# A change to a kernel

A Trainium2 kernel in Tile. Each change is traced through the code before it is run; then its result is given, and at the end why.

## The inputs

From the reference program:

~~~python
D_MODEL = 1024
BATCH = 1
SEQ = 128
DEPTH = 2
DEC_BATCH = 1
DEC_SEQ = 256
PAST_LEN = 128
GRID_W = 64
ROPE_BASE = 10000.0
CONV_W = 512
CONV_K = 31
DIFF_HEADS = 4
DIFF_HD = 64
DIFF_W = DIFF_HEADS * 2 * DIFF_HD
MLA_HEADS = 8
MLA_NOPE = 64
MLA_ROPE = 32
MLA_QK = MLA_NOPE + MLA_ROPE
MLA_V = 64
MLA_Q_RANK = 384
MLA_KV_RANK = 256
MLA_W = MLA_HEADS * MLA_V
N_BRANCH = 3
D_FF = 4 * D_MODEL
IN_COLS = 2 * CONV_W + 3 * DIFF_W + MLA_Q_RANK + MLA_KV_RANK + MLA_ROPE + N_BRANCH * D_MODEL
Q_BLOCK = 128
EPS = 1e-6
kernel_name = 'hybrid_diffusion_conformer_diffattn_mla_step'
_first_inputs = setup_inputs
_narrow_inputs = setup_inputs
~~~

The reference program's inputs, by name, type and shape:

~~~text
x_prompt: float32 [1, 128, 1024]
x_sample: float32 [1, 256, 1024]
cache_diff_k: float32 [1, 2, 128, 4, 128]
cache_diff_v: float32 [1, 2, 128, 4, 128]
cache_mla_ckv: float32 [1, 2, 128, 256]
cache_mla_kpe: float32 [1, 2, 128, 32]
c: float32 [1, 1024]
c_ctx: float32 [1024]
mod_w: float32 [2, 1024, 6144]
mod_b: float32 [2, 6144]
norm1_g: float32 [2, 1024]
w_in: float32 [2, 1024, 6304]
conv_dw: float32 [2, 31, 512]
conv_b: float32 [2, 512]
conv_norm_g: float32 [2, 512]
w_conv_out: float32 [2, 512, 1024]
diff_q_norm: float32 [2, 64]
diff_k_norm: float32 [2, 64]
diff_lambda: float32 [2, 4, 64]
diff_subln: float32 [2, 128]
w_diff_out: float32 [2, 512, 1024]
mla_q_a_norm: float32 [2, 384]
mla_kv_a_norm: float32 [2, 256]
w_uq: float32 [2, 384, 768]
w_ukv: float32 [2, 256, 1024]
mla_q_norm: float32 [2, 96]
mla_k_norm: float32 [2, 96]
w_mla_out: float32 [2, 512, 1024]
w_out: float32 [2, 1024, 1024]
norm2_g: float32 [2, 1024]
w_up: float32 [2, 1024, 4096]
w_down: float32 [2, 4096, 1024]
~~~

## The kernel

This version passes the check below. Parts that the changes do not touch are left out, as marked.

~~~python
import math
from contextlib import ExitStack
import numpy as np
import concourse.bacc as bacc
import concourse.bass as bass
import concourse.tile as tile
from concourse import mybir
from concourse.bass_utils import run_bass_kernel_spmd
from concourse.masks import make_identity
F32 = mybir.dt.float32
F32R = mybir.dt.float32r
I32 = mybir.dt.int32
BF16 = mybir.dt.bfloat16
AF = mybir.ActivationFunctionType
ALU = mybir.AluOpType
AX = mybir.AxisListType
PSUM = bass.MemoryType.PSUM
P = 128
D = 1024
KD = 8
L = 2
NP = 128
NS = 256
T = NP + NS
NT = 3
NK = 512
CB = 4
CK = 31
PAD = 15
UW = PAD + NP + PAD + NS + PAD
ZW = UW - 2 * PAD
ZSEG = ((0, 0, NP), (NP + PAD, NP, NS))
ZTOK = (0, NP + PAD, 2 * NP + PAD)
DH = 4
MH = 8
FB = 32
EPS = 1e-6
GRID_W = 64
SEGS = ((0, NP, 0), (NP, T, 1))
PV = {}
_o = 0
for _n, _w in (("n1", 8), ("n2", 8), ("modb", 48), ("cb", CB), ("cg", CB), ("dw", CB * CK),
               ("qa", 3), ("kva", 2), ("dq", 1), ("sub", 1), ("mq", 1), ("mk", 1)):
    PV[_n] = (_o, _o + _w)
    _o += _w
PVW = _o
ROW = {}
_o = 0
for _n, _w in (("dq", 64), ("dk", 64), ("mqt", 32), ("mkt", 32), ("lam", 256)):
    ROW[_n] = (_o, _o + _w)
    _o += _w
ROWW = _o
RT = {"dc": (0, 64), "dsn": (64, 128), "mc": (128, 160), "msn": (160, 192)}
RTW = 192
AB = 3
MODS = ((0, 1), (2, 5), (3, 4))
def weight_pieces():
    out = []
    def add(key, name, l, nkb, cols, per):
        for i, k0 in enumerate(range(0, nkb, per)):
            out.append(((l, *key, i), name, l, range(k0, min(k0 + per, nkb)), cols))
    def r(a, n):
        return list(range(a, a + n))
    def mod(l, s):
        for p in range(KD):
            add(("mod", s, p), "mod_w", l, KD, r(1024 * MODS[s][0] + P * p, P) + r(1024 * MODS[s][1] + P * p, P), 4)
    mod(0, 0)
    for l in range(L):
        for i in range(1 if l == 0 else AB):
            add(("u", i), "w_in", l, KD, r(512 + P * i, P) + r(P * i, P), 4)
        for c in range(2):
            for i in range(3):
                add(("qkv", i, c), "w_in", l, KD, r(1024 + 512 * i + 256 * c, 256), 4)
        add(("c", 0), "w_in", l, KD, r(2560, 256), 4)
        add(("c", 1), "w_in", l, KD, r(2816, 256), 4)
        add(("c", 2), "w_in", l, KD, r(3072, 160), 4)
        for i in range(1 if l == 0 else AB, 4):
            add(("u", i), "w_in", l, KD, r(512 + P * i, P) + r(P * i, P), 4)
        for g in range(2):
            add(("uq", g), "w_uq", l, 3, r(384 * g, 384), 2)
            add(("ukv", g), "w_ukv", l, 2, r(512 * g, 512), 2)
            for i in range(4):
                add(("g", 1 + g, i), "w_in", l, KD, r(3232 + 1024 * (1 + g) + 256 * i, 256), 4)
            for i in range(4):
                n, w = (("od", "w_diff_out"), ("om", "w_mla_out"))[g]
                add((n, i), w, l, 4, r(256 * i, 256), 4)
        if l == 0:
            mod(0, 2)
            mod(0, 1)
        for i in range(4):
            add(("g", 0, i), "w_in", l, KD, r(3232 + 256 * i, 256), 4)
            add(("oc", i), "w_conv_out", l, 4, r(256 * i, 256), 4)
        for i in range(4):
            add(("wo", i), "w_out", l, KD, r(256 * i, 256), 4)
        for f in range(2):
            for i in range(8):
                add(("up", f, i), "w_up", l, KD, r(2048 * f + 256 * i, 256), 4)
            for i in range(4):
                for j, k0 in enumerate(range(16 * f, 16 * f + 16, 4)):
                    out.append(((l, "dn", f, i, j), "w_down", l, range(k0, k0 + 4), r(256 * i, 256)))
    return out
PIECES = weight_pieces()
WOFF = {}
# ... lines 104 to 107 left out
WLEN = _o
PIECE = 1024
W = {"qT": 12, "kT": 20, "s0": 4, "s": 5, "t": 4, "od": 8, "mq": 10, "mk": 10, "ms": 7.5, "mt": 1.7, "bc": 8}
ENGINES = {mybir.EngineType.PE, mybir.EngineType.Activation, mybir.EngineType.DVE}
SLOT = {"z": 400, "tmp": 400, "tmpA": 400, "x": 388}
AHEAD = 400
SLOTS = {"h": 16, "z": 5, "ot": 3, "o": 12, "cq": 10, "G": 16, "tmp": 3, "tmpA": 2, "e": 3, "eT": 2, "x": 16}
PBANKS = {"mm": 3, "sc": 2, "tw": 1, "ta": 1, "av": 1}
TE = T + 2
class Body:
    def __init__(self, ctx, tc, t):
        self.tc, self.nc, self.t = tc, tc.nc, t
        self.V, self.A, self.E = self.nc.vector, self.nc.scalar, self.nc.tensor
        self.ctx = ctx
        self.n = 0
        self.todo, self.flags, self.pre = [], set(), {}
        self.cp = ctx.enter_context(tc.tile_pool(name="cp", bufs=1))
        self.wp = ctx.enter_context(tc.tile_pool(name="wp", bufs=1))
        self.hp = ctx.enter_context(tc.tile_pool(name="hp", bufs=1))
        self.dp = ctx.enter_context(tc.tile_pool(name="dp", bufs=1, space=bass.MemoryType.DRAM))
        self.ps = ctx.enter_context(tc.tile_pool(name="ps", bufs=1, space=PSUM))
    def nm(self, s):
        self.n += 1
        return f"{s}_{self.n}"
    def tl(self, pool, shape, tag, bufs=1, dt=F32):
        return pool.tile(shape, dt, tag=tag, name=self.nm(tag), bufs=bufs)
    def slot(self, tag, w=T, dt=F32):
        t = (self.xp if tag == "x" else self.hp).tile([P, SLOT.get(tag, T)], dt, tag=tag, name=self.nm(tag), bufs=SLOTS[tag])
        return t[:, :w]
    def psum(self, tag):
        return self.ps.tile([P, 512], F32, tag=tag, name=self.nm(tag),
                            bufs=PBANKS[tag])
    def raw(self, key, pool=None):
        off, nk, nc_ = WOFF[key]
        w = self.tl(pool or self.wp, [P, PIECE], "wr", 8 if pool else 4)
        with self.tc.high_priority(AHEAD):
            self.nc.sync.dma_start(
                out=w[:, : nk * nc_],
                in_=self.t["wts"][off : off + P * nk * nc_].rearrange("(p n) -> p n", p=P),
            )
        return w, nk, nc_
    def piece(self, key):
        if key in self.pre:
            return self.pre.pop(key)
        return self.split(self.raw(key))
    def split(self, raw):
        w, nk, nc_ = raw
        n = nk * nc_
        hi = self.tl(self.wp, [P, PIECE], "wh", 4, F32R)
        lo = self.tl(self.wp, [P, PIECE], "wl", 3, F32R)
        with self.tc.high_priority(AHEAD):
            self.A.copy(hi[:, :n], w[:, :n])
            self.V.tensor_tensor(lo[:, :n], w[:, :n], hi[:, :n].bitcast(F32), ALU.subtract)
        return (hi[:, :n].rearrange("p (k c) -> p k c", k=nk),
                lo[:, :n].rearrange("p (k c) -> p k c", k=nk))
    def passes(self, ps, ah, al, bh, bl, start, stop):
        self.E.matmul(ps, ah, bh, start=start, stop=False)
        self.E.matmul(ps, ah, bl, start=False, stop=False)
        self.E.matmul(ps, al, bh, start=False, stop=stop)
    def fm(self, pss, keys, act, n=T, cols=((0, P), (P, 2 * P)), first=True, last=True, k_outer=False):
        k0, nk = 0, len(act)
        for key in keys:
# ... lines 170 to 174 left out
            for j, k in jk:
                c = slice(*cols[j])
                ah, al = act[k0 + k]
                self.passes(pss[j][: cols[j][1] - cols[j][0], :n], hi[:, k, c], lo[:, k, c], ah, al,
                            first and k0 + k == 0, last and k0 + k == nk - 1)
                yield 1
            k0 += kn
    def tm(self, pss, n, keys, acts):
        k0, nk = 0, len(acts[0])
        for key in keys:
            hi, lo = self.piece(key)
            kn = hi.shape[1]
            for ps, act in zip(pss, acts):
                for k in range(kn):
                    ah, al = act[k0 + k]
                    self.passes(ps[:, :n], ah, al, hi[:, k, :], lo[:, k, :], k0 + k == 0, k0 + k == nk - 1)
                    yield n / T
            k0 += kn
    def after(self, n, f):
        self.todo.append([n, f])
    def tick(self, w):
        for e in self.todo:
            e[0] -= w
        while self.todo and self.todo[0][0] <= 0:
            self.todo.pop(0)[1]()
    def weave(self, main, *sides):
        st = [[g, 0, None] for g in sides]
        def step(e):
            if e[2] and e[2] not in self.flags:
                return False
            d = next(e[0], StopIteration)
            if d is StopIteration:
                st.remove(e)
            else:
                e[2] = d if isinstance(d, str) else None
                e[1] = 0 if e[2] else e[1] + d
            return True
        for w in main:
            if isinstance(w, str):
                while w not in self.flags:
                    assert any([step(e) for e in list(st)]), (w, [e[2] for e in st])
                continue
            self.tick(w)
            for e in list(st):
                e[1] -= w
                while e in st and e[1] <= 0 and step(e):
                    pass
                e[1] = max(e[1], 0) if e[2] else e[1]
        while st:
            assert any([step(e) for e in list(st)]), [e[2] for e in st]
        self.tick(1 << 20)
    @staticmethod
    def finish(g):
        try:
            while True:
                next(g)
        except StopIteration as e:
            return e.value
    @staticmethod
    def tok(act, tt):
        s = slice(tt * P, tt * P + P)
        return [(h[:, s], l[:, s]) for h, l in act]
    def rsqrt(self, v, n):
        V = self.V
        h = self.tl(self.hp, [P, 48], "nwh", 2, I32)[:, :n]
        y = self.tl(self.hp, [P, 48], "nwy", 4)[:, :n]
        a = self.tl(self.hp, [P, 48], "nwa", 2)[:, :n]
        V.tensor_scalar(h, v.bitcast(I32), 1, None, op0=ALU.logical_shift_right)
        V.tensor_scalar(y.bitcast(I32), h, -1, 0x5F3759DF, op0=ALU.mult, op1=ALU.add)
        for _ in range(3):
            V.tensor_tensor(a, y, y, ALU.mult)
            V.scalar_tensor_tensor(a, a, -0.5, v, ALU.mult, ALU.mult)
            V.scalar_tensor_tensor(y, a, 1.5, y, ALU.add, ALU.mult)
        return y
    def rstd_bc(self, acc, toks):
        V = self.V
        st = self.psum("tw")
        for i, o in enumerate(toks):
            self.E.matmul(st[:, i : i + 1], acc[:, o : o + P], self.ones[:, :1], start=True, stop=True)
        v = self.tl(self.hp, [P, 4], "nwv", 2)
        V.tensor_scalar(v[:, :NT], st[:, :NT], EPS, None, op0=ALU.add)
        y = self.rsqrt(v[:, :NT], NT)
        dg = self.slot("tmp")
        for i in range(NT):
            V.tensor_scalar(dg[:, i * P : (i + 1) * P], self.ident, y[:, i : i + 1], None, op0=ALU.mult)
        yield W["bc"]
        bc = self.psum("tw")
        self.E.matmul(bc[:, :T], self.ones, dg, start=True, stop=True)
        yield 1
        return bc
    def square_acc(self, acc, src, scale, first, w=T, tag="tmp"):
        if first:
            self.A.activation(acc[:, :w], src, AF.Square, scale=scale)
        else:
            s = self.slot(tag, ZW)
            self.A.activation(s[:, :w], src, AF.Square, scale=scale)
            self.V.tensor_tensor(acc[:, :w], acc[:, :w], s[:, :w], ALU.add)
    def hl(self, tag="h", w=T):
        return self.slot(tag, w, F32R), self.slot(tag, w, F32R)
    def mod_unit(self, l, s, p, pool=None):
        V, E = self.V, self.E
        ps = self.psum("mm")
        for h in range(2):
            w, _, n = self.raw((l, "mod", s, p, h), pool)
            for j in range(4):
                E.matmul(ps[32 * j : 32 * j + 32, :256], self.cond[:, 4 * h + j, :], w[:, j * 256 : j * 256 + 256],
                         start=h == 0, stop=h == 1, tile_position=(0, 32 * j))
        m = self.tl(pool, [P, 256], "m", 5) if pool else self.slot("tmpA", 256)
        self.A.copy(m, ps[:, :256])
        def rest():
            pt = self.psum("tw")
            for i in range(2):
                E.matmul(pt[:, 2 * i : 2 * i + 2], m[:, i * P : i * P + P], self.sel, start=True, stop=True)
            for i in range(2):
                b = 8 * MODS[s][i] + p
                V.tensor_scalar(self.modT[l][:, b, :], pt[:, 2 * i : 2 * i + 2],
                                self.pv[l][:, PV["modb"][0] + b : PV["modb"][0] + b + 1], None, op0=ALU.add)
        if pool:
            return rest
        self.after(4, rest)
    def mod_block(self, l, b):
        V = self.V
        w = self.tl(self.xp, [P, D], "wm", 2)
        with self.tc.high_priority(AHEAD):
            self.nc.sync.dma_start(out=w, in_=self.t["modwT"][l - 1, b * P : b * P + P, :])
        for c in range(2):
            j = self.tl(self.xp, [P, D], "wj", 1, BF16)
            V.scalar_tensor_tensor(j, w, 1.0, self.srow[:, c, :], ALU.mult, ALU.mult,
                                   accum_out=self.modT[l][:, b, c : c + 1])
        V.tensor_scalar(self.modT[l][:, b, :], self.modT[l][:, b, :],
                        self.pv[l][:, PV["modb"][0] + b : PV["modb"][0] + b + 1], None, op0=ALU.add)
    def scale_vec(self, l, blk, gname):
        a = self.tl(self.cp, [P, KD, 2], "scv", 2)
        g = self.pv[l][:, PV[gname][0] : PV[gname][1]]
        self.V.scalar_tensor_tensor(a, self.modT[l][:, blk : blk + KD, :], 1.0,
                                    g.unsqueeze(2).to_broadcast([P, KD, 2]), ALU.add, ALU.mult)
        return a
    def norm_consts(self, l, gname, sh, sc):
        self.na = self.scale_vec(l, sc, gname)
        self.nb = self.modT[l][:, sh : sh + KD, :]
    def ahead(self, b):
        V, A = self.V, self.A
        t = self.slot("tmp", TE)
        for s, e, c in SEGS:
            V.tensor_scalar(t[:, s:e], self.x[b][:, s:e], self.na[:, b, c : c + 1], None, op0=ALU.mult)
        V.tensor_copy(t[:, T:TE], self.nb[:, b, :])
        hi, lo = self.hl("x", TE)
        A.copy(hi, t)
        V.tensor_tensor(lo, t, hi.bitcast(F32), ALU.subtract)
        return hi, lo
    def norm_block(self, b, bc):
        g = self.norm_steps(b, bc)
        next(g)
        return next(g)
    def norm_steps(self, b, bc):
        hi, lo = self.hl()
        t = self.slot("tmpA")
        for s, e, c in SEGS:
            self.V.scalar_tensor_tensor(t[:, s:e], self.x[b][:, s:e], self.na[:, b, c : c + 1],
                                        bc[:, s:e], ALU.mult, ALU.mult)
            self.A.activation(hi[:, s:e], t[:, s:e], AF.Identity, bias=self.nb[:, b, c : c + 1], scale=1.0)
        yield
        for s, e, c in SEGS:
            self.V.scalar_tensor_tensor(lo[:, s:e], t[:, s:e], self.nb[:, b, c : c + 1], hi[:, s:e].bitcast(F32),
                                        ALU.add, ALU.subtract)
        yield hi, lo
    def rstd_sb(self, ahead=AHEAD):
        r = self.slot("G")
        with self.tc.high_priority(ahead):
            bc = self.finish(self.rstd_bc(self.acc, (0, P, 2 * P)))
            self.A.copy(r, bc[:, :T])
        return r
    def g_tile(self):
        return self.slot("G")
    def residual(self, l, ps, b, gate, ahead, sq):
        x = self.x[b]
        for s, e, c in SEGS:
            self.V.scalar_tensor_tensor(x[:, s:e], ps[:, s:e], self.modT[l][:, gate + b, c : c + 1],
                                        x[:, s:e], ALU.mult, ALU.add)
        if ahead:
            self.ah.append(self.ahead(b))
        if sq:
            if b == 0:
                self.acc = self.slot("z", ZW)
            self.square_acc(self.acc, x, 1.0 / 32.0, b == 0)
    def setup(self):
        nc, t, V = self.nc, self.t, self.V
        sp = ExitStack()
        self.sp = sp.enter_context(self.tc.tile_pool(name="sp", bufs=1))
        self.sp_close = sp.close
        craw = self.tl(self.cp, [P, KD, 2], "craw")
        self.cond = self.tl(self.cp, [P, KD, 32], "cond")
        th = self.tl(self.cp, [P, KD, 2], "cth")
        with self.tc.high_priority(1 << 16):
            nc.scalar.dma_start(out=craw, in_=t["cond"])
            V.memset(self.cond, 0.0)
            self.A.activation(th, craw, AF.Tanh, scale=0.5)
            V.tensor_scalar(th, th, 0.5, 0.5, op0=ALU.mult, op1=ALU.add)
            V.tensor_tensor(self.cond[:, :, 0:2], th, craw, ALU.mult)
        self.pv, self.modT = [], []
        for l in range(L):
            pv = self.tl(self.cp, [P, PVW], f"pv{l}")
            nc.gpsimd.dma_start(out=pv, in_=t["pv"][l])
            self.pv.append(pv)
            self.modT.append(self.tl(self.cp, [P, 48, 2], f"modT{l}"))
        self.x = [self.slot("G") for _ in range(KD)]
        self.xd = self.dp.tile([P, KD, T], F32, name="xd")
        self.ident = self.tl(self.cp, [P, P], "ident")
        make_identity(nc, self.ident)
        self.sel = self.tl(self.cp, [P, 2], "sel")
        V.tensor_reduce(self.sel, self.ident.rearrange("p (j c) -> p c j", j=4)[:, 0:2, :], AX.X, ALU.add)
        self.ones = self.tl(self.cp, [P, P], "ones")
        V.memset(self.ones, 1.0)
        self.rt = self.tl(self.cp, [P, 2, RTW], "rt")
        nc.gpsimd.dma_start(out=self.rt, in_=t["rope"])
        self.u = self.tl(self.cp, [P, CB, UW], "u")
        V.memset(self.u, 0.0)
    def cond_rows(self):
        self.srow = self.tl(self.xp, [P, 2, D], "srow")
        self.nc.gpsimd.dma_start(out=self.srow, in_=self.t["condrow"].partition_broadcast(P))
        for c in range(2):
            for i in range(0, D, 256):
                th = self.slot("tmp", 256)
                v = self.srow[:, c, i : i + 256]
                self.A.activation(th, v, AF.Tanh, scale=0.5)
                self.V.tensor_scalar(th, th, 0.5, 0.5, op0=ALU.mult, op1=ALU.add)
                self.V.tensor_tensor(v, th, v, ALU.mult)
    def layer_consts(self, l):
        V, nc = self.V, self.nc
        row = self.tl(self.cp, [P, ROWW], "row")
        nc.gpsimd.dma_start(out=row, in_=self.t["row"][l].partition_broadcast(P))
        self.rowt = row
        def r(n):
            return row[:, ROW[n][0] : ROW[n][1]]
        def fold(cn, sn, gain, w):
            c = self.rt[:, :, RT[cn][0] : RT[cn][1]]
            s = self.rt[:, :, RT[sn][0] : RT[sn][1]]
            cg = self.tl(self.cp, [P, 2, w], "cg" + gain)
            sg = self.tl(self.cp, [P, 2, w], "sg" + gain)
            g = r(gain)
            V.tensor_tensor(cg, c, g.unsqueeze(1).to_broadcast([P, 2, w]), ALU.mult)
            q = w // 4
            g4 = g.rearrange("p (a h j) -> p a h j", a=2, h=2)
# ... lines 418 to 426 left out
        lp = r("lam").rearrange("p (f d) -> p f d", f=4)
        pr = self.tl(self.cp, [P, 2, 64], "lpr")
        V.tensor_tensor(pr, lp[:, 0:4:2, :], lp[:, 1:4:2, :], ALU.mult)
        s = self.tl(self.cp, [P, 2], "lsum")
        V.tensor_reduce(s, pr, AX.X, ALU.add)
        self.A.activation(s, s, AF.Exp)
        li = 0.8 - 0.6 * math.exp(-0.3 * l)
        self.neglam = self.tl(self.cp, [P, 1], "neglam")
        V.tensor_tensor(self.neglam, s[:, 1:2], s[:, 0:1], ALU.subtract)
        V.tensor_scalar(self.neglam, self.neglam, -li, None, op0=ALU.add)
        self.sub = self.tl(self.cp, [P, 1], "sub")
        a, b = PV["sub"]
        V.tensor_scalar(self.sub, self.pv[l][:, a:b], 1.0 - li, None, op0=ALU.mult)
        self.dw = self.tl(self.cp, [P, CB * CK], "dwh")
        a, b = PV["dw"]
        V.tensor_scalar(self.dw, self.pv[l][:, a:b], 0.5, None, op0=ALU.mult)
        self.cgh = self.tl(self.cp, [P, CB], "cgh")
        a, b = PV["cg"]
        V.tensor_scalar(self.cgh, self.pv[l][:, a:b], 0.5, None, op0=ALU.mult)
    def rope(self, x, tab, n, w):
        V = self.V
        cg, sg = tab
        q = w // 4
        def half(a, k):
            return a.rearrange("p n (a h j) -> p n a h j", a=2, h=2)[:, :, :, k, :]
        for i in range(2):
            tm = self.slot("tmp", n * w).rearrange("p (n w) -> p n w", n=n)
            for h in range(2):
                V.tensor_tensor(half(tm, h), half(x[:, i], 1 - h),
                                sg[:, i, :].rearrange("p (a h j) -> p a h j", a=2, h=2)[:, :, h, :]
                                .unsqueeze(1).to_broadcast([P, n, 2, q]), ALU.mult)
            V.tensor_tensor(x[:, i], x[:, i], cg[:, i, :].unsqueeze(1).to_broadcast([P, n, w]), ALU.mult)
            V.tensor_tensor(x[:, i], x[:, i], tm, ALU.add)
    def sumsq(self, dst, src, scale, n, d, tag="tmp"):
        s = self.slot(tag, ZW)[:, : n * d].rearrange("p (n d) -> p n d", d=d)
        self.A.activation(s, src, AF.Square, scale=scale)
        self.V.tensor_reduce(dst, s, AX.X, ALU.add)
    def qkv(self, l, h, c):
        V, A, t = self.V, self.A, self.t
        d = self.d[c]
        v = self.tl(self.ap, [P, 4, 256], "v", 3)
        cs = slice(256 * c, 256 * c + 256)
        self.nc.gpsimd.dma_start(out=v[:, 3, :], in_=t["cv"][l][:, cs])
        d["v"] = v
        for i in range(3):
# ... lines 472 to 494 left out
            else:
                xf = xs.rearrange("p t (n d) -> p (t n) d", d=64)
                V.tensor_tensor(xf, xf, y.unsqueeze(2).to_broadcast([P, NT * 4, 64]), ALU.mult)
                dk = self.rowt[:, ROW["dk"][0] : ROW["dk"][1]]
                V.tensor_tensor(x4[:, 0], x4[:, 0], dk.unsqueeze(1).to_broadcast([P, 4, 64]), ALU.mult)
                self.nc.scalar.dma_start(out=t["nk"][l][:, cs], in_=xs[:, 0, :])
                self.rope(x4[:, 1:3], self.tab["dk"], 4, 64)
            d["qk"[i]] = xs
            self.flags.add(f"{'qk'[i]}{c}")
    def qkv_T(self, l, c):
        A, E = self.A, self.E
        d = self.d[c]
        for i in range(2):
# ... lines 508 to 515 left out
            for hh in range(2):
                pt = self.psum("tw")
                for j in range(NT):
                    E.transpose(pt[:, j * P : j * P + P], xs[:, j, hh * P : hh * P + P], self.ident)
                if i == 0:
                    a, b = PV["dq"]
                    A.activation(dst[:, hh, 0:P], pt[:, 0:P], AF.Identity, scale=self.pv[l][:, a:b])
                    A.copy(dst[:, hh, P:T], pt[:, P:T])
                else:
                    A.copy(dst[:, hh, 0:T], pt[:, :T])
                yield 2
        self.flags.add(f"kT{c}")
    def cproj(self, l, h):
        V, A = self.V, self.A
# ... lines 530 to 532 left out
        for i in range(3):
# ... lines 534 to 536 left out
            for j, ps in enumerate(pss):
                b = 2 * i + j
                if b < 3:
                    hi = self.slot("cq", T, F32R)
                    lo = self.slot("cq", T, F32R)
                    g = self.pv[l][:, PV["qa"][0] + b : PV["qa"][0] + b + 1]
                    A.activation(hi, ps[:, :T], AF.Identity, scale=g)
                    V.scalar_tensor_tensor(lo, ps[:, :T], g, hi.bitcast(F32), ALU.mult, ALU.subtract)
# ... lines 545 to 555 left out
    def cproj_norms(self, l):
        V, A, E, t = self.V, self.A, self.E, self.t
# ... lines 558 to 560 left out
        for i in range(NT):
            E.matmul(st[:, i : i + 1], self.accq[:, i * P : i * P + P], self.ones[:, :1], start=True, stop=True)
        self.cqe = self.tl(self.ap, [P, NT], "cqe", 1)
        V.tensor_scalar(self.cqe, st[:, :NT], EPS, EPS, op0=ALU.add, op1=ALU.mult)
# ... lines 565 to 567 left out
        cc = self.slot("tmp", 256).rearrange("p (b t) -> p b t", b=2)
        self.nc.sync.dma_start(out=cc, in_=t["cckvT"][l])
        ch = self.tl(self.ap, [P, 2, P], "cch", 1, F32R)
        cl = self.tl(self.ap, [P, 2, P], "ccl", 1, F32R)
# ... lines 572 to 575 left out
        for b in range(2):
            x = self.hold[b]
            g = self.pv[l][:, PV["kva"][0] + b : PV["kva"][0] + b + 1]
            V.scalar_tensor_tensor(x, x, g, bc[:, :T], ALU.mult, ALU.mult)
            self.nc.scalar.dma_start(out=t["nckv"][l][:, b, :], in_=x[:, 0:P])
# ... lines 581 to 585 left out
        yield 4
        pt = self.psum("tw")
        for i in range(NT):
            E.transpose(pt[:, i * P : i * P + 96], self.kx[0:96, i * P : i * P + P], self.ident[0:96, 0:96])
        kss = self.tl(self.ap, [P, 4], "kss", 1)
        pe = self.tl(self.ap, [P, 4, 32], "pe", 1)
        self.nc.sync.dma_start(out=pe[:, 3, :], in_=t["cpe"][l])
        V.tensor_copy(pe[:, 0:3, :], pt[:, :T].rearrange("p (t d) -> p t d", t=NT)[:, :, 64:96])
        self.nc.scalar.dma_start(out=t["npe"][l], in_=pe[:, 0, :])
        sq = self.slot("tmp", P).rearrange("p (t d) -> p t d", t=4)
        V.tensor_tensor(sq, pe, pe, ALU.mult)
        V.tensor_reduce(kss, sq, AX.X, ALU.add)
        V.tensor_scalar(kss, kss, 1.0 / 96.0, EPS, op0=ALU.mult, op1=ALU.add)
        mkt = self.rowt[:, ROW["mkt"][0] : ROW["mkt"][1]]
# ... lines 600 to 602 left out
        V.tensor_copy(pg[:, 1:3, :], pe[:, 1:3, :])
        self.rope(pg[:, 1:3, :].unsqueeze(2), self.tab["mkt"], 1, 32)
        self.kpe, self.kss = pg, kss
        self.flags.add("ckv")
    def softmax2(self, q, k, tt, k0, n, scale, s1):
        V, A, E = self.V, self.A, self.E
        nm = self.tl(self.ap, [P, 2], "nm", 4)
        qs = slice(tt * P, tt * P + P)
        ks = slice(k0, k0 + n)
        if n <= 256 and q[0].shape[0] > 64:
            sc = self.psum("sc")
            parts = [sc[:, c * n : c * n + n] for c in range(2)]
            for c in range(2):
                E.matmul(parts[c], q[c][:, qs], k[c][:, ks], start=True, stop=True)
            V.tensor_reduce(nm, sc[:, : 2 * n].rearrange("p (c k) -> p c k", c=2), AX.X, ALU.max, negate=True)
        else:
            parts = []
            for c in range(2):
                sc = self.psum("sc")
                E.matmul(sc[:, :n], q[c][:, qs], k[c][:, ks], start=True, stop=True)
                V.tensor_reduce(nm[:, c : c + 1], sc[:, :n], AX.X, ALU.max, negate=True)
                parts.append(sc[:, :n])
        V.tensor_tensor(nm, nm, scale, ALU.mult)
# ... lines 626 to 632 left out
    def weightsT(self, e, n):
        pt = self.psum("ta")
        for j in range(0, n, P):
            self.E.transpose(pt[:, j : j + P], e[:, j : j + P], self.ident)
        eT = self.slot("eT")
        self.A.copy(eT[:, :n], pt[:, :n])
        return eT
    def to_fm(self, o, gain):
        V, A, E = self.V, self.A, self.E
        pt = self.psum("ta")
        for tt in range(NT):
            E.transpose(pt[:, tt * P : tt * P + P], o[:, tt, :], self.ident)
        hi = self.slot("o", T, F32R)
        lo = self.slot("o", T, F32R)
        if gain is None:
            A.copy(hi, pt[:, :T])
            V.tensor_tensor(lo, pt[:, :T], hi.bitcast(F32), ALU.subtract)
        else:
            A.activation(hi, pt[:, :T], AF.Identity, scale=gain)
            V.scalar_tensor_tensor(lo, pt[:, :T], gain, hi.bitcast(F32), ALU.mult, ALU.subtract)
        return hi, lo
    def diff_attention(self, c):
        V, A, E = self.V, self.A, self.E
# ... lines 656 to 658 left out
        o = [self.slot("ot").rearrange("p (t e) -> p t e", t=NT) for _ in range(2)]
        units = [(tt, hd) for tt in range(NT) for hd in range(2)]
        st, av = {}, None
        def scores(tt, hd):
# ... lines 663 to 705 left out
    def mla_q(self, l, g):
        V, A = self.V, self.A
# ... lines 708 to 728 left out
    def mla_kv(self, l, g):
        V, A = self.V, self.A
# ... lines 731 to 734 left out
        for pr in range(2):
# ... lines 736 to 753 left out
            k8 = kr.rearrange("p i n d -> p (i n) d")
            V.tensor_tensor(k8[:, :, 0:64], k8[:, :, 0:64], y.unsqueeze(2).to_broadcast([P, 8, 64]), ALU.mult)
            V.tensor_tensor(kr[:, :, :, 64:96], self.kpe[:, 2 * pr : 2 * pr + 2, :].unsqueeze(2).to_broadcast([P, 2, 4, 32]),
                            y.rearrange("p (i n) -> p i n", i=2).unsqueeze(3).to_broadcast([P, 2, 4, 32]), ALU.mult)
            ks.append(kr)
        self.m[g].update(ks=ks, vm=vm)
        self.flags.add(f"mk{g}")
    def mla_T(self, l, g):
        A, E = self.A, self.E
# ... lines 763 to 768 left out
        for hh in range(4):
            pt = self.psum("tw")
            for tt in range(NT):
                E.transpose(pt[0:96, tt * P : tt * P + P], m["x4"][:, tt, hh, :], self.ident)
            A.activation(qs[hh // 2][0:96, hh % 2, :], pt[0:96, :T], AF.Identity,
                         scale=self.pv[l][0:96, PV["mq"][0] : PV["mq"][1]])
            if hh < 3:
                yield 2
# ... lines 777 to 780 left out
        for pr in range(2):
            kT = self.tl(self.ap, [P, 2, NK], "kT", 3)
            for i in range(2):
                hh = 2 * pr + i
                pt = self.psum("tw")
                for tt in range(4):
                    E.transpose(pt[0:96, tt * P : tt * P + P], m["ks"][tt // 2][:, tt % 2, hh, :], self.ident)
                A.activation(kT[0:96, i, :], pt[0:96, :], AF.Identity,
                             scale=self.pv[l][0:96, PV["mk"][0] : PV["mk"][1]])
                yield 2
            m["pairs"].append((qs[pr], kT))
        self.flags.add(f"mkT{g}")
    def mla_attention(self, g):
        V, A, E = self.V, self.A, self.E
        yield f"mkT{g}"
        pairs, vm, qsc = (self.m[g][n] for n in ("pairs", "vm", "qsc"))
        for pr, (qT, kT) in enumerate(pairs):
            o = self.slot("ot").rearrange("p (t e) -> p t e", t=NT)
            for tt in range(NT):
# ... lines 800 to 816 left out
                V.tensor_tensor(o[:, tt, :].rearrange("p (h e) -> p h e", h=2),
                                av[:, :P].rearrange("p (h e) -> p h e", h=2),
                                r.unsqueeze(2).to_broadcast([P, 2, 64]), ALU.mult)
            yield 2
            if g == 1:
# ... lines 822 to 826 left out
    def conv_in(self, l, b, act, rstd=None):
        V, A = self.V, self.A
# ... lines 829 to 835 left out
        else:
            bias = self.tl(self.cp, [P, 4], "ubias")
            V.tensor_scalar(bias[:, 0:2], pg[:, T:TE], 0.5, None, op0=ALU.mult)
            V.tensor_tensor(th, pg[:, :T], rstd, ALU.mult)
# ... lines 840 to 852 left out
    def conv(self, l):
        z = [self.slot("z", ZW) for _ in range(CB)]
        cb = PV["cb"][0]
        acc = self.slot("z", ZW)
        for b in range(CB):
            self.V.tensor_scalar(z[b], self.u[:, b, 0:ZW], self.dw[:, b * CK : b * CK + 1],
                                 self.pv[l][:, cb + b : cb + b + 1], op0=ALU.mult, op1=ALU.add)
            for k in range(1, CK):
                self.V.scalar_tensor_tensor(z[b], self.u[:, b, k : k + ZW],
                                            self.dw[:, b * CK + k : b * CK + k + 1], z[b], ALU.mult, ALU.add)
            self.square_acc(acc, z[b], 512 ** -0.5, b == 0, ZW, "tmpA")
        self.z, self.zacc = z, acc
    def conv_norm(self):
        V, A = self.V, self.A
# ... lines 867 to 883 left out
    def gate(self, l, br, i, h):
        out = []
        pss = [self.psum("mm") for _ in range(2)]
        yield from self.fm(pss, [(l, "g", br, i, 0), (l, "g", br, i, 1)], h)
        for ps in pss:
            g = self.g_tile()
            self.A.activation(g, ps[:, :T], AF.Tanh, scale=0.5)
            out.append(g)
        return out
    def branch_out(self, l, key, i, o, gate, m):
        V = self.V
        tag = "sc" if key == "oc" else "mm"
        pss = [self.psum(tag) for _ in range(2)]
        yield from self.fm(pss, [(l, key, i, 0)], o)
        for j, ps in enumerate(pss):
            g = gate[j]
            V.scalar_tensor_tensor(g, g, 1.0, ps[:, :T], ALU.add, ALU.mult)
            if m is not None:
                V.tensor_tensor(m[2 * i + j], m[2 * i + j], g, ALU.add)
    def first_norm(self):
        V, m = self.V, self.modT[0]
        na = self.na = self.tl(self.cp, [P, KD, 2], "na0")
        self.nb = m[:, 0:KD, :]
        h, rests, steps = [None] * KD, [], {}
        def rest(b):
            rests[b]()
            g = PV["n1"][0] + b
            V.tensor_scalar(na[:, b, :], m[:, 8 + b, :], 1.0, self.pv[0][:, g : g + 1], op0=ALU.add, op1=ALU.mult)
        def norm(*bs):
            for b in bs:
                if b >= 0:
                    steps[b] = self.norm_steps(b, r)
                    next(steps[b])
                else:
                    h[~b] = next(steps[~b])
        def conv(n):
            for _ in range(n):
                next(cv)
        cv = self.conv_in(0, 0, h)
        with self.tc.manual_schedule(engines=ENGINES):
            for b in range(KD):
                if b == 2:
                    self.acc = self.slot("z", ZW)
                    for k in range(KD):
                        with self.tc.high_priority(AHEAD):
                            self.nc.sync.dma_start(out=self.x[k], in_=self.t["xT"][:, k, :])
                        self.square_acc(self.acc, self.x[k], 1.0 / 32.0, k == 0)
                if b == 5:
# ... lines 932 to 956 left out
    def mixers(self, l):
# ... lines 958 to 967 left out
        self.ap = ap.enter_context(self.tc.tile_pool(name=f"ap{l}", bufs=1))
# ... lines 969 to 975 left out
        self.xp = self.xs.enter_context(self.tc.tile_pool(name=f"xp{l}", bufs=1))
        if l + 1 < L:
            self.cond_rows()
        self.norm_consts(l, "n2", 24, 32)
        self.x, out, self.ah = [], [], []
        for i in range(4):
            gc = yield from self.gate(l, 0, i, h)
            yield from self.branch_out(l, "oc", i, self.oc, gc, m)
            for b in (2 * i, 2 * i + 1):
                hi, lo = self.hl()
                self.A.activation(hi, m[b], AF.Copy, scale=0.5)
                self.V.scalar_tensor_tensor(lo, m[b], 0.5, hi.bitcast(F32), ALU.mult, ALU.subtract)
                out.append((hi, lo))
                x = self.slot("G")
                self.nc.gpsimd.dma_start(out=x, in_=self.t["xT"][:, b, :] if l == 0 else self.xd[:, b, :])
                self.x.append(x)
        for i in range(4):
            pss = [self.psum("sc" if i % 2 else "mm") for _ in range(2)]
            yield from self.fm(pss, [(l, "wo", i, 0), (l, "wo", i, 1)], out)
            for j, ps in enumerate(pss):
                self.residual(l, ps, 2 * i + j, 16, True, True)
    def dense(self, l, h, m):
        units = [(s, p) for s in (2, 1) for p in range(KD)] if l == 0 else []
        def unit(n):
            for _ in range(n):
                if units:
                    self.mod_unit(0, *units.pop(0))
                    yield 4
        yield from self.qkv(l, h, 0)
        yield from self.qkv(l, h, 1)
        yield from self.cproj(l, h)
        todo = list(range(1 if l == 0 else AB, CB))
        yield from self.conv_in(l, todo.pop(0), h)
        yield from unit(1)
        yield from self.mla_q(l, 0)
        for b in todo:
            yield from self.conv_in(l, b, h)
            yield from unit(1)
        if l == 0:
            yield from self.mla_kv(l, 0)
        for i in range(4):
            m += yield from self.gate(l, 1, i, h)
            yield from unit(1)
            if l > 0 and i == 0:
                yield from self.mla_kv(l, 0)
            if i == (1 if l == 0 else 2):
                yield from self.mla_q(l, 1)
            if i == (2 if l == 0 else 3):
                yield from self.mla_kv(l, 1)
        yield "od1"
        for i in range(4):
            yield from self.branch_out(l, "od", i, self.od, m[2 * i : 2 * i + 2], None)
            yield from unit(1)
        self.flags.add("od")
        gm = []
        for i in range(4):
            gm += yield from self.gate(l, 2, i, h)
            yield from unit(1)
        yield "om1"
        self.conv(l)
        for i in range(4):
            yield from self.branch_out(l, "om", i, self.om, gm[2 * i : 2 * i + 2], m)
            if i == 0:
                self.flags.add("z")
            yield from unit(1)
        yield from unit(len(units))
        yield "oc"
    def chains(self, l):
        for c in range(2):
            yield from self.qkv_T(l, c)
        yield from self.cproj_norms(l)
        for g in range(2):
            yield from self.mla_T(l, g)
        yield from self.conv_norm()
    def attention(self):
        for c in range(2):
            yield from self.diff_attention(c)
        for g in range(2):
            yield from self.mla_attention(g)
    def mlp(self, l):
        V, A = self.V, self.A
        rstd = self.rstd_sb()
        act = self.ah
        last = l + 1 == L
        todo = [] if last else [*range(16), *range(24, 40), *range(16, 24), *range(40, 48)]
        def mod(n):
            for _ in range(n):
                if todo:
                    self.mod_block(l + 1, todo.pop(0))
        for f in range(2):
            fs = []
            for i in range(8):
                pss = [self.psum("sc" if i % 2 else "mm") for _ in range(2)]
                yield from self.fm(pss, [(l, "up", f, i, 0), (l, "up", f, i, 1)], act, TE)
                for ps in pss:
                    r = self.slot("tmp", TE)
                    V.tensor_copy(r[:, T:TE], ps[:, T:TE])
                    V.tensor_tensor(r[:, :T], ps[:, :T], rstd, ALU.mult)
                    for s, e, c in SEGS:
                        A.activation(r[:, s:e], r[:, s:e], AF.Relu, bias=r[:, T + c : T + c + 1])
                    A.activation(r[:, :T], r[:, :T], AF.Square)
                    hi, lo = self.slot("h", T, F32R), self.slot("o" if len(fs) < 12 else "cq", T, F32R)
                    A.copy(hi, r[:, :T])
                    V.tensor_tensor(lo, r[:, :T], hi.bitcast(F32), ALU.subtract)
                    fs.append((hi, lo))
                mod(1)
            if f == 1 and not last:
                self.norm_consts(l + 1, "n1", 0, 8)
                self.ah = []
            for i in range(4):
                pp = [self.psum("mm" if i % 2 == 0 else "sc") for _ in range(2)]
                yield from self.fm(pp, [(l, "dn", f, i, j) for j in range(4)], fs)
                for j in range(2):
                    b = 2 * i + j
                    with self.tc.high_priority(2000):
                        self.residual(l, pp[j], b, 40, *[f == 1 and not last] * 2)
                    if f == 1:
                        dst = self.t["yT"] if last else self.xd
                        self.nc.scalar.dma_start(out=dst[:, b, :], in_=self.x[b])
                    mod(2)
    def run(self):
        self.setup()
        for l in range(L):
            if l > 0:
                self.layer_consts(l)
            self.finish(self.mixers(l))
            self.finish(self.mlp(l))
        self.xs.close()
def blocks(a, n):
    return np.ascontiguousarray(np.moveaxis(a.reshape(*a.shape[:-1], n, P), -1, 0))
def rope_tables():
    out = np.zeros((P, 2, RTW), np.float32)
    tok = np.arange(NS)
    pos = np.stack([tok // GRID_W, tok % GRID_W], 1).astype(np.float32)
    for w, cn, sn in ((64, "dc", "dsn"), (32, "mc", "msn")):
        half = w // 2
        inv = np.float32(10000.0) ** (-np.arange(0, half, 2, dtype=np.float32) / np.float32(half))
        ang = pos[:, :, None] * inv
        c, s = np.cos(ang), np.sin(ang)
        cc = np.stack([c, c], 2).reshape(NS, w)
        ss = np.stack([-s, s], 2).reshape(NS, w)
        for n, v in ((cn, cc), (sn, ss)):
            out[:, :, RT[n][0] : RT[n][1]] = v.reshape(2, P, w).transpose(1, 0, 2)
    return out
def arrays(i):
    f = {k: np.asarray(v) for k, v in i.items()}
    a = {}
    wts = np.empty(WLEN, np.float32)
    for key, name, l, kb, cols in PIECES:
        off, nk, nc_ = WOFF[key]
        w = f[name][l][kb[0] * P : (kb[-1] + 1) * P, :]
        c = np.asarray(cols)
        cuts = np.split(c, np.where(np.diff(c) != 1)[0] + 1)
        w = np.concatenate([w[:, q[0] : q[-1] + 1] for q in cuts], 1)
        wts[off : off + P * nk * nc_] = w.reshape(nk, P, nc_).transpose(1, 0, 2).reshape(-1)
    a["wts"] = wts
    x = np.concatenate([f["x_prompt"][0], f["x_sample"][0]], 0)
    a["xT"] = np.ascontiguousarray(x.reshape(T, KD, P).transpose(2, 1, 0))
    cond = np.stack([f["c_ctx"], f["c"][0]], 0)
    a["condrow"] = np.ascontiguousarray(cond)
    a["modwT"] = np.ascontiguousarray(f["mod_w"][1:].transpose(0, 2, 1))
    a["cond"] = np.ascontiguousarray(cond.reshape(2, KD, P).transpose(2, 1, 0))
    pv = np.ones((L, P, PVW), np.float32)
    row = np.empty((L, ROWW), np.float32)
    for l in range(L):
        def put(n, v):
            pv[l, : v.shape[0], PV[n][0] : PV[n][1]] = v
        put("n1", blocks(f["norm1_g"][l], KD))
        put("n2", blocks(f["norm2_g"][l], KD))
        put("modb", blocks(f["mod_b"][l], 48))
        put("cb", blocks(f["conv_b"][l], CB))
        put("cg", blocks(f["conv_norm_g"][l], CB))
        put("dw", f["conv_dw"][l].reshape(CK, CB, P).transpose(2, 1, 0).reshape(P, CB * CK))
        put("qa", blocks(f["mla_q_a_norm"][l], 3))
        put("kva", blocks(f["mla_kv_a_norm"][l], 2))
        put("dq", np.concatenate([f["diff_q_norm"][l]] * 2)[:, None])
        put("sub", f["diff_subln"][l][:, None])
        put("mq", f["mla_q_norm"][l][:64, None])
        put("mk", f["mla_k_norm"][l][:64, None])
        for n, v in (("dq", f["diff_q_norm"][l]), ("dk", f["diff_k_norm"][l]),
                     ("mqt", f["mla_q_norm"][l][64:]), ("mkt", f["mla_k_norm"][l][64:]),
                     ("lam", f["diff_lambda"][l].reshape(-1))):
            row[l, ROW[n][0] : ROW[n][1]] = v
    a["pv"], a["row"] = pv, row
    a["rope"] = rope_tables()
    a["ckT"] = np.ascontiguousarray(f["cache_diff_k"][0].transpose(0, 3, 2, 1))
    a["cv"] = np.ascontiguousarray(f["cache_diff_v"][0].reshape(L, P, 512))
    a["cckvT"] = np.ascontiguousarray(f["cache_mla_ckv"][0].reshape(L, P, 2, P).transpose(0, 3, 2, 1))
    a["cpe"] = np.ascontiguousarray(f["cache_mla_kpe"][0])
    return a
OUTS = {"yT": (P, KD, T), "nk": (L, P, 512), "nv": (L, P, 512), "nckv": (L, P, 2, P), "npe": (L, P, 32)}
def kernel(**inputs):
    nc = bacc.Bacc("TRN2", target_bir_lowering=False, num_devices=1, dynamic_dma_scratch_size=2048)
    arr = arrays(inputs)
    t = {n: nc.dram_tensor(n, a.shape, mybir.dt.from_np(a.dtype), kind="ExternalInput").ap() for n, a in arr.items()}
    for n, s in OUTS.items():
        t[n] = nc.dram_tensor(n, s, F32, kind="ExternalOutput").ap()
# ... lines 1173 to 1175 left out
    y = r["yT"].transpose(2, 1, 0).reshape(T, D)
    return (np.ascontiguousarray(y[None, :NP]), np.ascontiguousarray(y[None, NP:]),
            r["nk"].reshape(1, L, P, DH, P), r["nv"].reshape(1, L, P, DH, P),
            r["nckv"].transpose(0, 3, 2, 1).reshape(1, L, P, 256), r["npe"].reshape(1, L, P, 32))
~~~

## The check

Each version is built for the chip and then run in the instruction-level simulator with its race detector on. The run must end, and the outputs must be finite and agree with the reference within bounds. A version can fail by a data race, a semaphore race, a deadlock, NaN or inf, wrong values, a read of memory that it has not written, or a refusal by the build. The simulator fills memory that was never written with NaN and refuses most reads of bytes that still belong to an earlier tile. Tile gives a tile its slot at its first write; tiles of one tag take their slots in the order in which the code first writes them, while other ready work may be reordered; a deadlock over slots is found when the kernel is built.

## Change 1, to the kernel above

~~~diff
--- before.py
+++ after.py
@@ -53,7 +53,7 @@
 RT = {"dc": (0, 64), "dsn": (64, 128), "mc": (128, 160), "msn": (160, 192)}
 RTW = 192
 AB = 3
-MODS = ((0, 1), (2, 5), (3, 4))
+MODS = ((0, 1, 8, 8), (2, 2, 1, 4), (3, 1, 8, 8))
 def weight_pieces():
     out = []
     def add(key, name, l, nkb, cols, per):
@@ -62,8 +62,9 @@
     def r(a, n):
         return list(range(a, a + n))
     def mod(l, s):
-        for p in range(KD):
-            add(("mod", s, p), "mod_w", l, KD, r(1024 * MODS[s][0] + P * p, P) + r(1024 * MODS[s][1] + P * p, P), 4)
+        for p in range(MODS[s][3]):
+            a = MODS[s][0] * D + MODS[s][1] * p * P
+            add(("mod", s, p), "mod_w", l, KD, r(a, P) + r(a + MODS[s][2] * P, P), 4)
     mod(0, 0)
     for l in range(L):
         for i in range(1 if l == 0 else AB):
@@ -271,6 +272,10 @@
             self.V.tensor_tensor(acc[:, :w], acc[:, :w], s[:, :w], ALU.add)
     def hl(self, tag="h", w=T):
         return self.slot(tag, w, F32R), self.slot(tag, w, F32R)
+    @staticmethod
+    def mod_cols(s, p):
+        a, d = MODS[s][0] * KD + MODS[s][1] * p, MODS[s][2]
+        return slice(a, a + d + 1, d)
     def mod_unit(self, l, s, p, pool=None):
         V, E = self.V, self.E
         ps = self.psum("mm")
@@ -284,11 +289,13 @@
         def rest():
             pt = self.psum("tw")
             for i in range(2):
-                E.matmul(pt[:, 2 * i : 2 * i + 2], m[:, i * P : i * P + P], self.sel, start=True, stop=True)
-            for i in range(2):
-                b = 8 * MODS[s][i] + p
-                V.tensor_scalar(self.modT[l][:, b, :], pt[:, 2 * i : 2 * i + 2],
-                                self.pv[l][:, PV["modb"][0] + b : PV["modb"][0] + b + 1], None, op0=ALU.add)
+                E.transpose(pt[:, i * P : i * P + P], m[:, i * P : i * P + P], self.ident)
+            t = self.tl(self.cp, [P, 2, 2], "modt", 2)
+            V.tensor_reduce(t, pt[:, : 2 * P].rearrange("p (i j c) -> p i c j", i=2, j=4)[:, :, 0:2, :], AX.X, ALU.add)
+            b = self.mod_cols(s, p)
+            o = PV["modb"][0]
+            V.tensor_tensor(self.modT[l][:, b, :], t, self.pv[l][:, o + b.start : o + b.stop : b.step]
+                            .unsqueeze(2).to_broadcast([P, 2, 2]), ALU.add)
         if pool:
             return rest
         self.after(4, rest)
@@ -296,7 +303,7 @@
         V = self.V
         w = self.tl(self.xp, [P, D], "wm", 2)
         with self.tc.high_priority(AHEAD):
-            self.nc.sync.dma_start(out=w, in_=self.t["modwT"][l - 1, b * P : b * P + P, :])
+            self.nc.sync.dma_start(out=w, in_=self.t["modwT"][l, b * P : b * P + P, :])
         for c in range(2):
             j = self.tl(self.xp, [P, D], "wj", 1, BF16)
             V.scalar_tensor_tensor(j, w, 1.0, self.srow[:, c, :], ALU.mult, ALU.mult,
@@ -381,8 +388,6 @@
         self.xd = self.dp.tile([P, KD, T], F32, name="xd")
         self.ident = self.tl(self.cp, [P, P], "ident")
         make_identity(nc, self.ident)
-        self.sel = self.tl(self.cp, [P, 2], "sel")
-        V.tensor_reduce(self.sel, self.ident.rearrange("p (j c) -> p c j", j=4)[:, 0:2, :], AX.X, ALU.add)
         self.ones = self.tl(self.cp, [P, P], "ones")
         V.memset(self.ones, 1.0)
         self.rt = self.tl(self.cp, [P, 2, RTW], "rt")
@@ -995,7 +1000,7 @@
             for j, ps in enumerate(pss):
                 self.residual(l, ps, 2 * i + j, 16, True, True)
     def dense(self, l, h, m):
-        units = [(s, p) for s in (2, 1) for p in range(KD)] if l == 0 else []
+        units = [(s, p) for s in (2, 1) for p in range(MODS[s][3])] if l == 0 else []
         def unit(n):
             for _ in range(n):
                 if units:
@@ -1057,11 +1062,12 @@
         rstd = self.rstd_sb()
         act = self.ah
         last = l + 1 == L
-        todo = [] if last else [*range(16), *range(24, 40), *range(16, 24), *range(40, 48)]
+        todo = [] if last else [(l, b) for b in range(40, 48)] + [
+            (l + 1, b) for b in (*range(16), *range(24, 40), *range(16, 24), *range(40, 48))]
         def mod(n):
             for _ in range(n):
                 if todo:
-                    self.mod_block(l + 1, todo.pop(0))
+                    self.mod_block(*todo.pop(0))
         for f in range(2):
             fs = []
             for i in range(8):
@@ -1133,7 +1139,7 @@
     a["xT"] = np.ascontiguousarray(x.reshape(T, KD, P).transpose(2, 1, 0))
     cond = np.stack([f["c_ctx"], f["c"][0]], 0)
     a["condrow"] = np.ascontiguousarray(cond)
-    a["modwT"] = np.ascontiguousarray(f["mod_w"][1:].transpose(0, 2, 1))
+    a["modwT"] = np.ascontiguousarray(f["mod_w"].transpose(0, 2, 1))
     a["cond"] = np.ascontiguousarray(cond.reshape(2, KD, P).transpose(2, 1, 0))
     pv = np.ones((L, P, PVW), np.float32)
     row = np.empty((L, ROWW), np.float32)
~~~

### Trace

1. The diff, hunk by hunk.
 - `MODS` becomes 4-tuples: first group, block step, distance between the pair, count.
 - `weight_pieces.mod` computes column starts from them and affects the `wts` layout.
 - `mod_cols` is new and returns a slice of two blocks.
 - `mod_unit.rest` replaces two matmuls against `self.sel` with two transposes into `pt` (tag "tw"). A new `modt` tile (pool cp, 2 slots), a `tensor_reduce` and one `tensor_tensor` into `modT[l]` follow.
 - `mod_block` indexes `modwT` with `l` in place of `l - 1`.
 - `setup` drops `sel`.
 - `dense` has fewer units for s = 1.
 - `mlp` puts layer 0's blocks 40 to 47 at the front of `todo`, whose entries are now pairs.
 - `arrays` keeps both layers in `modwT`.

2. Do the columns and blocks agree? For s = 0, `a = p * 128` and the pair starts at a and a + 1024, so the blocks are p and 8 + p. `mod_cols(0, 7)` gives slice(7, 16, 8), which is blocks 7 and 15. For s = 1, p = 0 gives columns 2048 and 2176, with slice(16, 18, 1); p = 3 gives blocks 22 and 23. For s = 2, p = 7 gives columns 3968 and 4992, blocks 31 and 39, with slice(31, 40, 8). A span of 9 with step 8 must yield two elements; `lp[:, 1:4:2, :]` in the kernel likewise takes two elements from a span of 3. Each unit still holds 256 columns in two pieces of four K blocks, so `raw` reads 1024 columns as earlier. The indices close.

3. Is the new reduction the same sum? The matmuls leave K chunk j at partitions 32j to 32j+31 of `ps`. `cond` is 32 wide and zeroed by `V.memset(self.cond, 0.0)`, so all 128 rows of `m` are finite. A transpose puts row 32j + c at column 32j + c of `pt`. The view `"p (i j c) -> p i c j"` with i = 2 and j = 4 has c = 32; the slice 0:2 gives [P, 2, 2, 4], and the reduction over j gives [P, 2, 2]. The old `sel` had ones at rows 32j + c, which is the same sum.

4. Are these operands legal? `pt` receives 256 fp32 columns, 1 KiB of a 2 KiB bank, and both transposes write fp32. The second one clearing written bits harms nothing, because nothing accumulates; this follows the Trainium skill's PSUM page. The `tensor_reduce` has one PSUM input, and the `tensor_tensor` has two SBUF inputs, both starting at partition 0. `pv` as [P, 2] stepped by 8, then unsqueezed to [P, 2, 2], has the same form as the broadcast in `scale_vec`. `self.ident` is written in `setup` before the mixers. Two `modt` slots suffice: each tile is reduced into and consumed by the very next Vector line, on a dependency that Tile tracks. `modt` holds 16 bytes per slot, so space moves very little.

5. Does anything still read `self.sel`? No printed line does. Parts of `first_norm` and `mixers` are left out, so their text cannot be checked.

6. Who now writes layer 0's blocks 40 to 47? `dense` has 8 + 4 = 12 units, covering 24 to 39 and 16 to 23. The other eight come from `mod_block(0, b)`. In `mlp(0)`, f = 0, the eight trips over `i` each call `mod(1)`, popping (0, 40) through (0, 47). The first `self.residual(l, pp[j], b, 40, ...)` comes after those eight. `modwT` has shape (2, 6144, 1024), so index 0 is valid and row 47 * 128 + 127 = 6143 is in range. `srow` is filled by `cond_rows()` in mixers(0), before the MLP. Layer 0's gate is sound.

7. Are there enough calls to drain the longer list? `todo` held 16 + 16 + 8 + 8 = 48 blocks and now holds 8 + 48 = 56. The calls per f are eight `mod(1)` in the up loop, plus `mod(2)` inside `for j in range(2)` inside `for i in range(4)`: 8 + 4 * 2 * 2 = 24. Two values of f give 48, which drained the old list exactly. The new list is left with 56 - 48 = 8 entries.

8. Which entries remain? Calls 1 to 8 take layer 0's 40 to 47. Calls 9 to 24 take layer 1's 0 to 15, done before `norm_consts(l + 1, "n1", 0, 8)` at f = 1. Calls 25 to 40 take layer 1's 24 to 39, and calls 41 to 48 take 16 to 23. The leftovers are (1, 40) through (1, 47). `todo` is local to `mlp(0)` and is discarded on return.

9. Could another writer cover `modT[1][:, 40:48, :]`? In `mlp(1)`, `last` is true and `todo` is []. In `dense`, units are [] for l = 1. `weight_pieces` calls `mod` only for layer 0, so no wts pieces exist for layer 1's modulation. `modT1` is allocated in `setup` without a memset. The omitted lines of `mixers` are not printed; the former list already supplied all 48 layer 1 blocks, and no printed line passes on the leftovers.

10. Who reads those bytes? In `mlp(1)`, f = 0, i = 0, j = 0, `residual(1, pp[0], 0, 40, False, False)` uses `self.modT[l][:, gate + b, c : c + 1]`, block 40, as the scalar of `scalar_tensor_tensor` into `x`. All eight x blocks take such a gate, twice. `modT1` has its own slot in the one-buffer pool cp from its first write, so no earlier tile's claim applies to it. The simulator's fill there is NaN, so NaN * ps + x is NaN. At f = 1 those x blocks are sent to `yT`.

11. Weighing: the transpose, the slices and layer 0's late gate hold. The certain fault on every schedule is the short drain of `todo`, eight blocks too few for layer 1's last gate. Its cause is an unwritten part of a live tile, and its appearance is NaN in the residual and in `yT`. The forecast is a NaN failure, with the never-written read as the close alternative label.

Verdict before the run: it produces NaN or inf (chance of passing: 3 in 100).

### Result

The version read memory that it had not written, or went out of bounds.

~~~text
RuntimeError: Attempt to read data for sbuf tensor modT1_7_85 (id: 12) accessed memory that's uninitialized
~~~

## Trying a fix

Steps 7 to 10 found it. The message's `modT1_7_85` is layer 1's `modT1`, the seventh name that `nm` gives in `setup`; blocks 40 to 47 stay unwritten, eight calls short. A repair can supply eight more drains, after layer 0's gate blocks have gone first.

~~~diff
--- before.py
+++ after.py
@@ -1085,5 +1085,5 @@
                     V.tensor_tensor(lo, r[:, :T], hi.bitcast(F32), ALU.subtract)
                     fs.append((hi, lo))
-                mod(1)
+                mod(2 - f)
             if f == 1 and not last:
                 self.norm_consts(l + 1, "n1", 0, 8)
~~~

The calls become 16 + 16 for f = 0 and 8 + 16 for f = 1, which is 56, the length of `todo`. Layer 0's blocks 40 to 47 still precede the first `residual`, and layer 1's 0 to 15 precede `norm_consts`. The new risk is more `wm` and `wj` turnover among the up products, but `mod(2)` already runs at that step among the down products. A hidden fault in left-out lines remains possible. Chance of passing: 91 in 100.

The patched version passed the check.

The run confirms that eight more pops cure the fault; the patched version was not run on a chip. The cause's "eight calls short" and the forecast's "The calls become" count pops: `mod` is called 16 times per `f`. Nothing of the change is given up, but each `f` = 0 up trip now carries two blocks. By the code, draining the rest of `todo` after the loop over `f` would also write those blocks before layer 1; that version was not run.

## Why change 1 failed

The deciding rule, that unwritten SBUF bytes may as a rule not be read by a Vector instruction, comes from the message; the missing write and the Vector reader come from the code. Before the change the pops equalled the 48 entries, so every block was written before layer 1.

A chip would be harmed too (not run): the code gives layer 1's last gate whatever bytes SBUF held, and these scale the MLP output in `yT`.

The trace in hindsight. The cause was right, but the predicted symptom was not. Steps 7 to 9 decided it, and their numbers recount correctly as pops, which the trace names calls.

Step 10, "so NaN * ps + x is NaN", and step 11, "The forecast is a NaN failure", are false as the outcome: the read was refused as uninitialized, before any NaN was reported. Step 11 named that only as the alternative.

Steps 5 and 9 noted left-out lines of `first_norm` and `mixers`. The result supports step 9, since part of that tile did stay unwritten. The patched version keeps the new transposes, slices and dropped `sel` and passes, which bears out steps 2 to 5 for the simulator as a whole, though no run tested those hunks alone. The trace named no second fault, and none showed.

To carry over. When entries are added to a work list that is drained by a fixed number of calls spread through a loop nest, count the entries those calls take over all trips against the new length. Then name the reader of each entry left over.
